# A change to a kernel

A Trainium2 kernel in raw Bass. Each change is traced through the code before it is run; then its result is given, and at the end why.

## The inputs

From the reference program:

~~~python
D_MODEL = 1024
BATCH = 1
SEQ = 1024
DEPTH = 1
D_MIX = 2 * D_MODEL
ATTN_WIDTH = D_MIX // 2
V_HEAD_DIM = 128
QK_HEAD_DIM = V_HEAD_DIM // 2
ATTN_HEADS = ATTN_WIDTH // V_HEAD_DIM
Q_WIDTH = ATTN_HEADS * 2 * QK_HEAD_DIM
K_WIDTH = ATTN_HEADS * 2 * QK_HEAD_DIM
V_WIDTH = ATTN_HEADS * V_HEAD_DIM
LRU_WIDTH = D_MIX - ATTN_WIDTH
LRU_BLOCKS = 8
LRU_BLOCK = LRU_WIDTH // LRU_BLOCKS
LRU_C = 8.0
CONV_WIDTH = 4
Q_BLOCK = 128
NORM_EPS = 1e-6
IN_SPLITS = (Q_WIDTH, K_WIDTH, V_WIDTH, ATTN_WIDTH, LRU_WIDTH, LRU_WIDTH)
D_IN_PROJ = sum(IN_SPLITS)
SPLIT_POINTS = tuple(int(v) for v in np.cumsum(IN_SPLITS)[:-1])
SSD_D_INNER = 1024
SSD_HEAD_DIM = 64
SSD_HEADS = SSD_D_INNER // SSD_HEAD_DIM
SSD_GROUPS = 2
SSD_STATE = 128
SSD_CONV = 4
SSD_CHUNK = 128
SSD_CONV_DIM = SSD_D_INNER + 2 * SSD_GROUPS * SSD_STATE
ATTN_HEAD_DIM = 128
ATTN_HEADS_PER_GROUP = 4
DILATED_GROUPS = ((128, 1), (512, 4), (2048, 16))
ATTN_WIDTH_2 = ATTN_HEADS_2 * ATTN_HEAD_DIM
EPS = 1e-6
def setup_inputs(seed=0):
    out = dict(first_inputs(seed))
    for name, value in second_inputs(seed + 1).items():
        if name != "x":
            out[name + "_2"] = value
    return out
def setup_inputs(seed=0):
    import zlib
    import numpy as np
    out = dict(_drawn_inputs(seed))
    spreads = {}
    factors = {'lambda_q1': 3.446,
     'lambda_q2': 8.0,
     'b_rgate': 8.0,
     'b_igate': 8.0,
     'b_ada_2': 3.487,
     'conv_b_2': 8.0,
     'd_skip_2': 8.0,
     'ssd_norm_w_2': 5.191,
     'q_norm_w_2': 8.0,
     'k_norm_w_2': 8.0,
     'pool_scale_2': 4.861}
    for name, (base, spread) in spreads.items():
        noise = np.random.default_rng([zlib.crc32(name.encode()), seed]).standard_normal(out[name].shape)
        drawn = base * np.exp(spread * noise) if base else spread * noise
        out[name] = __import__('jax').numpy.asarray(drawn.astype(out[name].dtype))
    for name, factor in factors.items():
        out[name] = (out[name] * factor).astype(out[name].dtype)
    return out
~~~

## The kernel

This version passes the check below. Parts that the changes do not touch are left out, as marked.

~~~python
import math
from contextlib import ExitStack
import concourse.bass as bass
import numpy as np
from concourse import mybir
F32 = mybir.dt.float32
F32R = mybir.dt.float32r
BF16 = mybir.dt.bfloat16
ALU = mybir.AluOpType
ACT = mybir.ActivationFunctionType
AX = mybir.AxisListType.X
ds = bass.ds
P = 128
D = 1024
T = 1024
KT = D // P
TT = T // P
# ... lines 18 to 38 left out
SO_0 = Z_0 + KT
DIL_HEADS = 12
DL_0 = SO_0 + 2 * KT
DL_ROUNDS = 4
DL_ROUND = 10
AO_0 = DL_0 + DL_ROUNDS * DL_ROUND
U_0 = AO_0 + 2 * KT
MX_0 = U_0 + KT
PO_0 = MX_0 + 2
# ... lines 48 to 56 left out
    at = 0
# ... lines 58 to 68 left out
class Count:
    def __init__(self, sem):
        self.sem, self.base, self.off, self.var, self.per = sem, 0, 0, None, 0
    def enter(self, var, per):
        self.base, self.off, self.var, self.per = self.base + self.off, 0, var, per
    def leave(self, rounds):
        assert self.off == self.per, (self.sem, self.off, self.per)
        self.base, self.off, self.var = self.base + self.per * rounds, 0, None
# ... lines 77 to 82 left out
    def settle(self, eng, ins):
        self.up(ins)
        eng.wait_ge(self.sem, self.value())
# ... lines 86 to 92 left out
    def at(name, kb, shape, dt=F32):
        size = 4 * int(np.prod(shape[1:]))
        assert kb * 1024 + size <= k.top, (name, kb, size)
        return nc.alloc_sbuf_tensor_at(name, shape, dt, offset=base + int(kb * 1024))[:]
    def sem(name):
        return ctx.enter_context(nc.semaphore(name))
    k.at, k.sem = at, sem
# ... lines 100 to 108 left out
    k.F = k.Y
    k.hhi = at("h_hi", k.H, [P, KT, T], F32R)
    k.hlo = at("h_lo", k.H + 32, [P, KT, T], F32R)
    k.bank = [ctx.enter_context(nc.psum_tensor(f"proj_bank{c}", [P, HALF], F32)) for c in range(2)]
    k.aux = ctx.enter_context(nc.psum_tensor("aux_banks", [P, 6, HALF], F32))
    k.ident = k.const[:, IDENT:IDENT + P]
# ... lines 115 to 124 left out
    k.s_hi = sem("slab_hi_made")
# ... lines 126 to 131 left out
    k.vstep, k.astep = Count(k.s_vstep), Count(k.s_astep)
    k.s_sum, k.s_var, k.s_col, k.s_spread = sem("norm_summed"), sem("norm_var"), sem("norm_rstd"), sem("norm_spread")
    k.s_normed, k.s_high, k.s_low = sem("normed"), sem("normed_high"), sem("normed_low")
    k.s_gates, k.s_mixed = sem("branch_gates"), sem("branch_mixed")
    k.s_x = [sem(f"x_loaded_{i}") for i in range(KT // X_TILES)]
    k.norms, k.splits, k.branches = 0, 0, 0
# ... lines 138 to 140 left out
    a, _ = PARAM_COLS[name]
    return k.par[:, a + i:a + i + n]
def param_dyn(k, name, i, step=1):
    a, _ = PARAM_COLS[name]
    return k.par[:, ds(i * step + a, 1)]
def begin(k, eng):
    if k.stage:
        eng.wait_ge(k.s_stage, 3 * k.stage)
def end(k, eng):
    eng.drain().then_inc(k.s_stage, 1)
def project(k, pe, slab, slot, chunk, bank, hi, lo, ks=range(KT), first=True, last=True, counts=True, ready=None):
# ... lines 152 to 160 left out
        mm = pe.matmul(bank, k.wlo[:, slot, wk, :], hi[:, xk, cols], start=False, stop=last and a == len(ks) - 1)
    if counts:
        mm.then_inc(k.s_proj, 1)
def weight_split(k, block):
    nc = k.nc
    @block.gpsimd
    def _(pool):
        def one(slab, slot, round_, reuse):
            pool.wait_ge(k.s_raw[slot], (round_ + 1) * 16)
            if reuse:
                pool.wait_ge(k.s_proj, slab * 2 - 2)
            pool.sem_inc(k.s_begun, 1)
            pool.tensor_copy(k.whi[:, slot], k.raw[:, slot]).then_inc(k.s_hi, 1)
            pool.wait_ge(k.s_hi, slab + 1)
            pool.tensor_tensor(k.wlo[:, slot], k.raw[:, slot], k.whi[:, slot].bitcast(F32), ALU.subtract).then_inc(k.s_split, 1)
# ... lines 176 to 214 left out
    def _(dve):
        begin(k, dve)
        dve.wait_ge(k.s_sum, n + 1)
        dve.tensor_scalar(k.stat, k.aux[:, bank0 + 1, 0:TT], 1.0 / feats, EPS, ALU.mult, ALU.add).then_inc(k.s_var, 1)
        dve.wait_ge(k.s_var, 2 * n + 2)
        dve.reciprocal(k.rstd, k.stat).then_inc(k.s_col, 1)
    @block.scalar
    def _(act):
        begin(k, act)
        act.wait_ge(k.s_var, 2 * n + 1)
        act.activation(k.stat, k.stat, ACT.Sqrt).then_inc(k.s_var, 1)
    return n + 1, k.aux[:, bank0:bank0 + 2, :].rearrange("p a b -> p (a b)")
def square_sum_stage(k, name, block, src, sq, ssum, loaded=None):
    s_sq, s_free = k.sem(f"{name}_squared"), k.sem(f"{name}_square_used")
    @block.scalar
    def _(act):
        begin(k, act)
        for t in range(KT):
            if loaded is not None:
                act.wait_ge(loaded[t // X_TILES], 16)
            if t >= 2:
                act.wait_ge(s_free, t - 1)
            act.activation(ssum if t == 0 else sq[:, t % 2], src(t), ACT.Square).then_inc(s_sq, 1)
        end(k, act)
    @block.vector
    def _(dve):
        begin(k, dve)
        dve.wait_ge(s_sq, 1)
        for t in range(1, KT):
            dve.wait_ge(s_sq, t + 1)
            ins = dve.tensor_tensor(ssum, ssum, sq[:, t % 2], ALU.add)
            ins.then_inc(s_free, 2 if t == 1 else 1)
            dve.wait_ge(s_free, t + 1)
        end(k, dve)
    @block.tensor
    def _(pe):
        begin(k, pe)
        end(k, pe)
    k.stage += 1
def norm_split_stage(k, block, src, ssum, gain, shift, tmp):
    spread, rb = rstd_stage(k, block, ssum, D, 0)
    done = k.splits * KT
# ... lines 257 to 259 left out
    def _(pe):
        end(k, pe)
    @block.vector
    def _(dve):
        dve.wait_ge(k.s_spread, spread)
        def low(t):
            dve.wait_ge(k.s_high, done + t + 1)
            hi = k.hhi[:, t, :].bitcast(F32)
            if shift is None:
                ins = dve.tensor_tensor(k.hlo[:, t, :], tmp[:, t % 2], hi, ALU.subtract)
            else:
                ins = dve.scalar_tensor_tensor(k.hlo[:, t, :], tmp[:, t % 2], shift(t), hi, ALU.add, ALU.subtract)
            ins.then_inc(k.s_low, 1)
# ... lines 273 to 281 left out
    def _(act):
        for t in range(KT):
            act.wait_ge(k.s_normed, done + t + 1)
            if shift is None:
                ins = act.activation(k.hhi[:, t, :], tmp[:, t % 2], ACT.Copy)
            else:
                ins = act.activation(k.hhi[:, t, :], tmp[:, t % 2], ACT.Identity, bias=shift(t))
            ins.then_inc(k.s_high, 1)
        end(k, act)
# ... lines 291 to 298 left out
    def _(sp):
        for i in range(KT // X_TILES):
            sp.dma_start(k.xt[:, i * X_TILES:(i + 1) * X_TILES], xT[i * X_TILES:(i + 1) * X_TILES].rearrange("k p t -> p k t")).then_inc(k.s_x[i], 16)
        load_slab(k, sp, wts, 0, 0, False)
        load_slab(k, sp, wts, 1, 1, False)
    @block.scalar
    def _(act):
        act.dma_start(k.par[:], params).then_inc(k.s_par, 16)
        act.dma_start(k.const[:], consts).then_inc(k.s_par, 16)
    @block.vector
    def _(dve):
        dve.memset(k.ones, 1.0).then_inc(k.s_ones, 1)
        dve.memset(k.one64[:], 1.0).then_inc(k.s_ones, 1)
def params_in(k, block):
    @block.vector
    def _(dve):
        dve.wait_ge(k.s_par, 32)
        dve.wait_ge(k.s_ones, 2)
def vectors_stage(k, block):
    tmp = k.at("setup_tmp", k.Y + 0.25, [P, 7, 8])
    k.s_vec, s_e = k.sem("vectors_made"), k.sem("vectors_exp")
    x, ab, e, relu, s, s2, p = (tmp[:, i] for i in range(7))
    @block.scalar
    def _(act):
        act.wait_ge(k.s_par, 32)
        act.activation(k.cond, param(k, "c", 0, 8), ACT.Silu).then_inc(s_e, 1)
        act.activation(ab, param(k, "lru_lam", 0, 8), ACT.Abs).then_inc(s_e, 1)
        act.wait_ge(s_e, 2)
        act.activation(e, ab, ACT.Exp, scale=-1.0).then_inc(s_e, 1)
    @block.vector
    def _(dve):
        dve.tensor_copy(k.mask.rearrange("p a b -> p (a b)"), k.const[:, IDENT:CAUSAL + P])
        dve.tensor_tensor(k.lamt[0:QK, 2:4], param(k, "lq", 0, 2)[0:QK], param(k, "lk", 0, 2)[0:QK], ALU.mult).then_inc(k.s_vec, 1)
        dve.tensor_scalar(k.subg, param(k, "subln_g"), 1.0 - LAM_INIT, None, ALU.mult)
        k.vstep.settle(dve, dve.tensor_scalar(relu, param(k, "lru_lam", 0, 8), -1.0, 0.0, ALU.mult, ALU.max))
        softplus_dve(k, dve, (s_e, 3), x, e, relu, s, s2, p)
        dve.tensor_scalar(k.cn, x, -8.0, None, ALU.mult)
        dve.tensor_scalar(k.ncn, x, 8.0, None, ALU.mult).then_inc(k.s_vec, 1)
        dve.wait_ge(k.s_vec, 2)
def lru_stage(k, block, wts, gate_w, ada_w):
# ... lines 339 to 346 left out
    s_evac, s_conv, s_gates, s_sig = k.sem("lru_evacuated"), k.sem("lru_conv_made"), k.sem("lru_gates"), k.sem("lru_sigmoids")
# ... lines 348 to 351 left out
    k.banks_read = (s_evac, 2 * LRU_SLABS + 2)
    EV, AD = 2, 6
    @block.sync
    def _(sp):
        with sp.Fori(0, LRU_BLOCKS) as n:
            for s in range(2):
                load_slab(k, sp, wts, n * 2 + (2 + s), s, True)
            for kt in range(KT):
                sp.wait_ge(s_ada_used, n * KT + (kt + 2))
                sp.dma_start(adaw[:, kt % 2], ada_w[ds(n, 1), kt].rearrange("a p m -> (a p) m")).then_inc(s_ada[kt % 2], 16)
# ... lines 362 to 423 left out
    def _(dve):
# ... lines 425 to 432 left out
        def columns(n):
            dve.wait_ge(s_col, n * 2 + 2)
            b0, _ = PARAM_COLS["b_ada"]
            ins = dve.tensor_tensor(k.mod_all[:, ds(n * AD, AD)], k.aux[:, 4, 0:AD], k.par[:, ds(n * AD + (b0 - AD), AD)], ALU.add)
            ins.then_inc(s_col, 1)
        with dve.Fori(0, LRU_BLOCKS) as n:
# ... lines 439 to 442 left out
            for tap in range(1, TAPS):
                a0, _ = PARAM_COLS["conv1_w"]
                ins = dve.scalar_tensor_tensor(xc[:], xpad[:, tap:tap + T], k.par[:, ds(n * TAPS + (a0 + tap), 1)], xc[:], ALU.mult, ALU.add)
# ... lines 446 to 449 left out
            for kt in range(KT):
# ... lines 451 to 453 left out
                else:
                    ins = dve.scalar_tensor_tensor(acc[:], adaw[:, kt % 2], k.cond[:, kt:kt + 1], acc[:], ALU.mult, ALU.add)
# ... lines 456 to 459 left out
            ins = dve.scalar_tensor_tensor(u[:], r[:], 1.0, u[:], ALU.add, ALU.mult)
# ... lines 461 to 463 left out
            ins = dve.tensor_tensor(g[:], g[:], r[:], ALU.mult)
# ... lines 465 to 476 left out
def attention_stage(k, block):
# ... lines 478 to 485 left out
    nmax, total, inv, lr = (k.small[:, 48 + 4 * i:50 + 4 * i] for i in range(4))
    mx = k.small[:, 64:66]
    score, turn, out = k.aux[:, 0:4, :], k.aux[:, 4, :], k.aux[:, 5, :]
    s_evac = k.sem("att_evacuated")
# ... lines 490 to 500 left out
    GROUPS = [-(-(i + 1) // 4) for i in range(TT)]
# ... lines 502 to 504 left out
    class Turns:
# ... lines 506 to 510 left out
        def done(self):
            return self.start + self.n
    def heads(eng, one):
# ... lines 514 to 519 left out
    def _(pe):
        pe.wait_ge(*k.banks_read)
        pe.sem_inc(s_evac, 2)
        def half(h, i):
            use = h * 8 + i
            pe.wait_ge(s_evac, use + 1)
            project(k, pe, h * 4 + (ATT_0 + i // 2), (i // 2) % 2, i % 2, k.bank[i % 2][:], k.hhi, k.hlo)
        def scores(h, par, i, step):
# ... lines 528 to 531 left out
            for c in range(2):
                rows = slice(c * QK, (c + 1) * QK)
# ... lines 534 to 563 left out
        def one(h, par, after, more):
            turns = Turns(h)
            for i in range(TT):
# ... lines 567 to 574 left out
                turned = turns.done()
# ... lines 576 to 592 left out
        first = Turns(0)
        first.start = 0
# ... lines 595 to 598 left out
        last = Turns(HEADS)
        last.start = uses(HEADS) - 2
# ... lines 601 to 605 left out
    def _(act):
# ... lines 607 to 609 left out
        def half(h, par, i):
            act.wait_ge(k.s_proj, h * 8 + (2 * ATT_0 + i + 1))
            cols = slice((i % 2) * HALF, (i % 2 + 1) * HALF)
            bank = k.bank[i % 2][:]
            if i // 2 == 3:
                ins = act.activation(k.y[:, ds(h, 1), cols].rearrange("p a b -> p (a b)"), bank, ACT.Silu)
            else:
                ins = act.activation((qt[:, par, cols], kt[:, par, cols], vt[:, cols])[i // 2], bank, ACT.Copy)
            ins.then_inc(s_evac, 1)
# ... lines 619 to 632 left out
        def one(h, par, after, more):
# ... lines 634 to 662 left out
    def _(dve):
# ... lines 664 to 682 left out
        def turned(turns):
# ... lines 684 to 695 left out
        def spread(turns, h, a):
# ... lines 697 to 699 left out
            ins = dve.scalar_tensor_tensor(o[:, cols], o[:, cols], k.subg, turn, ALU.mult, ALU.mult)
            ins.then_inc(s_turn_free, 1)
            dve.wait_ge(s_turn_free, turns.done() + 1)
            ins = dve.tensor_tensor(yt, yt, o[:, cols], ALU.mult)
            if a == 1:
                ins.then_inc(s_y, 1)
        def one(h, par, after, more):
            turns = Turns(h)
            for i in range(TT):
                step, nxt = (h * TT + (i + 1), i + 1) if i < TT - 1 else (h * TT + TT, 0)
# ... lines 710 to 726 left out
        first = Turns(0)
        first.start = 0
# ... lines 729 to 739 left out
        last = Turns(HEADS)
        last.start = uses(HEADS) - 2
# ... lines 742 to 747 left out
def out_project_stage(k, block):
# ... lines 749 to 753 left out
    s_hi, s_lo = k.sem("y_high"), k.sem("y_low")
    s_evac, s_added = k.sem("out1_evacuated"), k.sem("out1_added")
# ... lines 756 to 793 left out
def post_norm_stage(k, block, xT):
# ... lines 795 to 800 left out
    s_t, s_x1, s_sq, s_add = k.sem("post_normed"), k.sem("x1_made"), k.sem("x1_squares"), k.sem("x1_added")
    @block.tensor
    def _(pe):
        end(k, pe)
# ... lines 805 to 816 left out
    def _(dve):
        dve.wait_ge(k.s_spread, spread)
        def add(t):
# ... lines 820 to 835 left out
    def _(sp):
        with sp.Fori(LRU_SLABS // 2 + 1, N_SLABS // 2) as i:
            for q in range(2):
                load_slab(k, sp, wts, i * 2 + q, q, True)
        if N_SLABS % 2:
            load_slab(k, sp, wts, N_SLABS - 1, 0, True)
# ... lines 842 to 845 left out
    def _(dve):
        dve.scalar_tensor_tensor(k.gain1, k.mod[:, 8:16], 1.0, param(k, "norm1", 0, 8), ALU.add, ALU.mult).then_inc(s_gain, 1)
        dve.scalar_tensor_tensor(k.gain2, k.mod[:, 32:40], 1.0, param(k, "norm2", 0, 8), ALU.add, ALU.mult).then_inc(s_gain, 1)
        dve.wait_ge(s_gain, 2)
def ssd_norm_stage(k, block):
    F = k.F
    k.shi = k.at("ssd_y_hi", F + 48, [P, KT, T], F32R)
    k.slo = k.at("ssd_y_lo", F + 80, [P, KT, T], F32R)
    tmp = k.at("ssd_normed", F, [P, 2, T])
    GT = KT // 2
    s_var, s_root, s_col, s_b = (k.sem(f"ssd_norm_{n}") for n in ("var", "root", "rstd", "spread"))
    s_h, s_hi, k.s_slo = k.sem("ssd_normed"), k.sem("ssd_high"), k.sem("ssd_low")
    stat, rstd = k.small[:, 27:43], k.small[:, 100:116]
    @block.tensor
    def _(pe):
        begin(k, pe)
        pe.wait_ge(s_col, 1)
        for g in range(2):
            for j in range(TT):
                mm = pe.matmul(k.aux[:, 2 * g + j // 4, (j % 4) * P:(j % 4 + 1) * P],
                               rstd[:, g * TT + j:g * TT + j + 1].to_broadcast([P, P]), k.ident, start=True, stop=True)
            mm.then_inc(s_b, 1)
        end(k, pe)
    @block.scalar
    def _(act):
        begin(k, act)
        act.wait_ge(s_var, 1)
        act.activation(stat, stat, ACT.Sqrt).then_inc(s_root, 1)
        for t in range(KT):
            act.wait_ge(s_h, t + 1)
            act.activation(k.shi[:, t], tmp[:, t % 2], ACT.Copy).then_inc(s_hi, 1)
        end(k, act)
    @block.vector
    def _(dve):
# ... lines 880 to 883 left out
        def low(t):
            dve.wait_ge(s_hi, t + 1)
            dve.tensor_tensor(k.slo[:, t], tmp[:, t % 2], k.shi[:, t].bitcast(F32), ALU.subtract).then_inc(k.s_slo, 1)
# ... lines 887 to 898 left out
def ssd_inputs_stage(k, block):
    F = k.F
# ... lines 901 to 903 left out
    COLS = CHUNKS * SSD_HEADS
# ... lines 905 to 911 left out
    s_evac, s_conv, s_silu = k.sem("ssd_evacuated"), k.sem("ssd_convolved"), k.sem("ssd_silu")
# ... lines 913 to 919 left out
    sums, last = k.aux[:, 1, 0:COLS], k.aux[:, 2, 0:COLS]
# ... lines 921 to 946 left out
        pe.matmul(last, k.lastrow, cols_of(k.acol), start=True, stop=True).then_inc(s_cols, 1)
# ... lines 948 to 961 left out
        act.activation(e, e, ACT.Exp, scale=-1.0).then_inc(s_exp, 1)
# ... lines 963 to 989 left out
    def _(dve):
# ... lines 991 to 1000 left out
        with dve.Fori(0, CV_TILES // 2) as m:
            v.enter(m, 6)
            for b in range(2):
# ... lines 1004 to 1007 left out
                for t in range(1, TAPS):
                    ins = dve.scalar_tensor_tensor(cx[:, b], xpad[:, b, t:t + T], taps(t), cx[:, b], ALU.mult, ALU.add)
# ... lines 1010 to 1017 left out
        dve.tensor_tensor(cols_of(k.dlast), last, cols_of(k.acol), ALU.subtract).then_inc(s_diff, 1)
        end(k, dve)
    k.stage += 1
def ssd_mix_stage(k, block):
    F = k.F
# ... lines 1023 to 1034 left out
    s_ab, s_seg, s_exp, s_m = [k.sem(f"ssd_rows_loaded_{i}") for i in range(2)], k.sem("ssd_seg"), k.sem("ssd_seg_exp"), k.sem("ssd_m")
    s_diag, s_y = k.sem("ssd_diag"), k.sem("ssd_y_added")
    s_back, s_out = k.sem("ssd_y_turned"), k.sem("ssd_y_read")
# ... lines 1038 to 1043 stand in the diff
    def per_head(a, c, g):
        return a[:, c, g * GH:(g + 1) * GH].unsqueeze(2).broadcast_to([P, GH, SSD_P])
    heads_of = lambda a: a.rearrange("p (h e) -> p h e", h=GH)
    @block.tensor
    def _(pe):
        begin(k, pe)
        pe.sem_inc(s_z, 2)
        def z_half(g, i, pair, c):
            first = Z_0 + GT * g + pair
            pe.wait_ge(s_z, i * 4 + (2 * GT * g + 2 * pair + c + 1))
            project(k, pe, i * 2 + first, first % 2, c, k.bank[c][:], k.hhi, k.hlo)
        for g in range(2):
            ct, bt = k.cv[:, g, :], k.cv[:, 2 + g, :]
            def turn(c):
# ... lines 1058 to 1061 left out
                for f in range(4):
                    mm = pe.transpose(k.aux[:, c % 2, f * P:(f + 1) * P], k.cv[:, 4 + 4 * g + f, cols], k.ident)
# ... lines 1064 to 1110 left out
    def _(act):
        begin(k, act)
        def load(h, b):
            row = k.acd[ds(h, 1), :] if not isinstance(h, int) else k.acd[h:h + 1, :]
            act.dma_start(ab[:, b], row.broadcast_to([P, T])).then_inc(s_ab[b], 16)
# ... lines 1116 to 1118 left out
        def pair_of(g, i, pair, last=False):
# ... lines 1120 to 1125 left out
            for c in range(2):
                cols = slice(c * HALF, (c + 1) * HALF)
                act.wait_ge(k.s_proj, i * 4 + (2 * (Z_0 + GT * g + pair) + c + 1))
                dst = (k.cv[:, ds(i * 2 + g, 1), cols] if pair == 0 else szb[:, ds(i, 1), cols]).rearrange("p a b -> p (a b)")
# ... lines 1130 to 1144 left out
    def _(dve):
        begin(k, dve)
        dve.sem_inc(s_y, 2)
        for g in range(2):
# ... lines 1149 to 1163 left out
            for c in range(CHUNKS):
# ... lines 1165 to 1168 left out
                nxt = state[:, (c + 1) % 2]
# ... lines 1170 to 1174 left out
            with dve.Fori(0, GH // 2) as i:
# ... lines 1176 to 1188 left out
                for b in range(2):
                    h = i * 2 + (g * GH + b)
                    dve.wait_ge(s_diag, h + 1)
                    yh = ytok[:, :, ds(i * (2 * SSD_P) + b * SSD_P, SSD_P)]
                    dve.tensor_tensor(yh, yh, k.aux[:, b, :].rearrange("p (c e) -> p c e", c=CHUNKS), ALU.add).then_inc(s_y, 1)
            v.leave(GH // 2)
            for f in range(4):
                for a in range(2):
# ... lines 1197 to 1199 left out
                    dve.scalar_tensor_tensor(yt, yt, param(k, "d_skip", 4 * g + f), k.aux[:, a, :], ALU.mult, ALU.add).then_inc(s_out, 1)
                dve.wait_ge(s_out, g * 8 + 2 * f + 2)
                dve.wait_ge(s_z, 2 + 2 * (GT * g + f + 1))
                yt = k.cv[:, 4 + GT * g + f, :]
# ... lines 1204 to 1228 stand in the diff
        begin(k, act)
        with act.Fori(0, KT) as f:
            for c in range(2):
                act.wait_ge(k.s_proj, f * 4 + (2 * first + c + 1))
                act.wait_ge(k.s_mixed, f * 2 + (done + c + 1))
                act.activation(gate[:, c], k.bank[c][:], ACT.Sigmoid).then_inc(k.s_gates, 1)
        end(k, act)
# ... lines 1236 to 1241 stand in the diff
                dve.wait_ge(k.s_proj, f * 4 + (2 * first + c + 3))
                dve.wait_ge(k.s_gates, f * 2 + (done + c + 3))
                mt = mix[:, ds(f, 1), c * HALF:(c + 1) * HALF].rearrange("p a b -> p (a b)")
                if opens:
                    dve.tensor_tensor(mt, gate[:, c], out[:, c, :], ALU.mult).then_inc(k.s_mixed, 1)
                else:
                    v.settle(dve, dve.tensor_tensor(gate[:, c], gate[:, c], out[:, c, :], ALU.mult))
                    dve.tensor_tensor(mt, mt, gate[:, c], ALU.add).then_inc(k.s_mixed, 1)
        v.leave(KT)
        end(k, dve)
    k.stage += 1
DILATIONS = (1, 4, 16)
GROUPS = len(DILATIONS)
OUT_W = P + 2
# ... lines 1256 to 1258 left out
def spans(g, a):
    if g == 0:
        return [(a[:, 0:1, P:], slice(0, 1), slice(P, 2 * P)), (a[:, 1:, :], slice(1, TT), slice(0, 2 * P))]
    if g == 1:
# ... lines 1263 to 1269 stand in the diff
    sq = k.at("dil_squared", F + 72, [P, 2, T])
    p = k.at("dil_p", F + 80, [P, TT, 2 * P])
    pt = k.at("dil_p_turned", F + 88, [P, TT, 2 * P])
    oext = k.at("dil_out", F + 96, [P, GROUPS, TT, OUT_W])
    bias_in = k.at("dil_bias", F + 108.25, [P, GROUPS, 2 * P])
# ... lines 1275 to 1279 left out
    s_evac = k.sem("dil_evacuated")
    s_stat, s_var, s_root, s_col = (k.sem(f"dil_{n}") for n in ("summed", "var", "root", "rstd"))
    s_spread, s_norm = k.sem("dil_spread"), k.sem("dil_normed")
    s_vt, s_vtok = k.sem("dil_v_turned"), k.sem("dil_v_read")
    s_score, s_bias, s_max, s_exp = k.sem("dil_scored"), k.sem("dil_biased"), k.sem("dil_max_made"), k.sem("dil_exp")
    s_turn, s_pt = k.sem("dil_p_turns"), k.sem("dil_p_read")
# ... lines 1286 to 1306 stand in the diff
    def _(pe):
        begin(k, pe)
        def half(j, g, i):
            first = DL_0 + 3 * g + i // 2
            pe.wait_ge(s_evac, j * 18 + (6 * g + i + 1))
            project(k, pe, j * DL_ROUND + first, first % 2, i % 2, k.bank[i % 2][:], k.hhi, k.hlo)
        def statistics(j, g):
            pe.wait_ge(s_evac, j * 18 + (6 * g + 4 + 2))
# ... lines 1315 to 1319 left out
        def spread(j, g):
            pe.wait_ge(s_col, j * 3 + (g + 1))
            for b in range(2 * TT):
                mm = pe.matmul(spread_banks[:, b * P:(b + 1) * P], rstd[:, b:b + 1].to_broadcast([P, P]), k.ident, start=True, stop=True)
            mm.then_inc(s_spread, 1)
        def values(j, g):
            pe.wait_ge(s_evac, j * 18 + (6 * g + 6 + 2))
            pe.wait_ge(s_o, j * 3 + (g + 1))
# ... lines 1328 to 1330 left out
        def scores(j, g):
            pe.wait_ge(s_norm, j * 3 + (g + 1))
            before = blocks_before(g)
            for b in range(TT):
# ... lines 1335 to 1338 left out
                if g == GROUPS - 1 and b < 2:
                    mm.then_inc(k.s_proj, 1)
            mm.then_inc(s_score, 1)
        def turns(j, g):
            pe.wait_ge(s_exp, j * 3 * TT + (g + 1) * TT)
            before = blocks_before(g)
            for b in range(TT):
                if b in before:
                    pe.transpose(score[:, b, 0:P], p[:, b, 0:P], k.ident)
                mm = pe.transpose(score[:, b, P:], p[:, b, P:], k.ident)
            mm.then_inc(s_turn, 1)
# ... lines 1350 to 1355 stand in the diff
                    pe.matmul(out[:, b, :], pt[:, b, 0:P], vtok[:, g, (b - 1) * P:b * P], start=True, stop=False)
                mm = pe.matmul(out[:, b, :], pt[:, b, P:], vtok[:, g, b * P:(b + 1) * P], start=b not in before, stop=True)
            mm.then_inc(s_pv, 1)
        def one(j, g, more):
            scores(j, g)
            values(j, g)
# ... lines 1362 to 1367 stand in the diff
            product(j, g)
            if more:
                statistics(*after(j, g))
                half(*after(j, g), 4)
                spread(*after(j, g))
                half(*after(j, g), 5)
        for i in range(4):
            half(0, 0, i)
        statistics(0, 0)
        half(0, 0, 4)
        spread(0, 0)
        half(0, 0, 5)
        rounds(pe, one)
        end(k, pe)
    @block.scalar
    def _(act):
        begin(k, act)
        act.sem_inc(s_evac, 2)
        act.sem_inc(s_o, 1)
        def load_bias(j, g):
            act.dma_start(bias_in[:, g], bias[DL_ROUNDS * g + j] if isinstance(j, int) else bias[ds(j + DL_ROUNDS * g, 1)].rearrange("a p w -> (a p) w")).then_inc(s_bin[g], 16)
        def half(j, g, i):
# ... lines 1390 to 1402 left out
        def softmax(j, g):
            act.wait_ge(s_max, j * 3 + (g + 1))
            before = blocks_before(g)
            for b in range(TT):
                row = p[:, b, :] if b in before else p[:, b, P:]
                act.activation(row, row, ACT.Exp, bias=nmax[:, b:b + 1], accum_out=oext[:, g, b, P + 1:P + 2]).then_inc(s_exp, 1)
        def store(j, g):
            act.wait_ge(s_pv, j * 3 + (g + 1))
            act.activation(oext[:, g, :, 0:P], out, ACT.Copy).then_inc(s_o, 1)
            act.wait_ge(s_o, j * 3 + (g + 2))
            n = DL_ROUNDS * g + j
            rows = k.dild[n:n + 1] if isinstance(n, int) else k.dild[ds(n, 1)]
            if g == 0:
                act.dma_start(rows.rearrange("a (b p) w -> p (a b) w", p=P), oext[:, g]).then_inc(s_stored[g], 16)
            elif g == 1:
                by_residue = rows.rearrange("a (b p r) w -> r p (a b) w", p=P, r=DILATIONS[g])
                for r in range(DILATIONS[g]):
                    act.dma_start(by_residue[r], oext[:, g, 2 * r:2 * r + 2]).then_inc(s_stored[g], 16)
            else:
                by_half = rows.rearrange("a (i b s) w -> s (a i) b w", b=TT, s=2)
                for s in range(2):
                    act.dma_start(by_half[s], oext[s * 64:(s + 1) * 64, g]).then_inc(s_stored[g], 16)
        def one(j, g, more):
            nxt = after(j, g)
            if more:
                half(*nxt, 0)
# ... lines 1429 to 1442 stand in the diff
            half(0, 0, i)
# ... lines 1444 to 1452 stand in the diff
        begin(k, dve)
        dve.sem_inc(s_pt, 1)
        dve.sem_inc(s_bias, 1)
        for g in range(GROUPS):
            dve.sem_inc(s_stored[g], 1)
        def statistics(j, g):
            dve.wait_ge(s_stat, j * 3 + (g + 1))
            dve.tensor_scalar(stat, k.aux[:, 0, 0:2 * TT], 1.0 / P, EPS, ALU.mult, ALU.add).then_inc(s_var, 1)
            dve.wait_ge(s_root, j * 3 + (g + 1))
            dve.reciprocal(rstd, stat).then_inc(s_col, 1)
        def norm(j, g):
            dve.wait_ge(s_spread, j * 3 + (g + 1))
            for i, (a, w) in enumerate(((q, "q_norm"), (kk, "k_norm"))):
                ins = dve.scalar_tensor_tensor(a[:, g], a[:, g], param(k, w), spread_banks[:, i * T:(i + 1) * T], ALU.mult, ALU.mult)
            ins.then_inc(s_norm, 1)
        def values(j, g):
            dve.wait_ge(s_vt, j * 3 + (g + 1))
            dve.tensor_copy(vtok[:, g], k.aux[:, 4:6, :].rearrange("p a b -> p (a b)")).then_inc(s_vtok, 1)
        def softmax(j, g):
            dve.wait_ge(s_score, j * 3 + (g + 1))
            dve.wait_ge(s_bin[g], j * 16 + 16)
            dve.wait_ge(s_stored[g], j * (16 * STORES[g]) + 1)
            parts = list(zip(spans(g, score), spans(g, p)))
            for (s, blocks, cols), (x, _, _) in parts:
                w = cols.stop - cols.start
                n = s.shape[1]
                b = bias_in[:, g, cols].unsqueeze(1).broadcast_to([P, n, w])
                ins = dve.scalar_tensor_tensor(x, s, SCALE, b, ALU.mult, ALU.add)
            ins.then_inc(s_bias, 1)
            dve.wait_ge(s_bias, j * 3 + (g + 2))
            for x, blocks, _ in spans(g, p):
                ins = dve.tensor_reduce(oext[:, g, blocks, P], x, AX, ALU.max)
            v.settle(dve, ins)
            dve.tensor_scalar(nmax, oext[:, g, :, P], -1.0, None, ALU.mult).then_inc(s_max, 1)
        def turned(j, g):
            dve.wait_ge(s_turn, j * 3 + (g + 1))
            for (s, _, _), (x, _, _) in zip(spans(g, score), spans(g, pt)):
                ins = dve.tensor_copy(x, s)
            ins.then_inc(s_pt, 1)
# ... lines 1492 to 1497 stand in the diff
                norm(*after(j, g))
        statistics(0, 0)
        norm(0, 0)
# ... lines 1501 to 1575 stand in the diff
    F = k.F
    PAD = 16
    k.phi, k.plo = (k.at(f"pool_{n}", F + 32 + 32 * i, [P, KT, T], F32R) for i, n in enumerate(("hi", "lo")))
    u = k.at("pool_u", F + 96, [P, 2, PAD + T])
# ... lines 1580 to 1585 stand in the diff
        begin(k, pe)
        with pe.Fori(0, KT // 2) as m:
            for b in range(2):
                for c in range(2):
                    pe.wait_ge(s_u, m * 4 + (2 * b + c + 1))
                    project(k, pe, m * 2 + (U_0 + b), (U_0 + b) % 2, c, k.bank[c][:], k.hhi, k.hlo)
        end(k, pe)
    @block.scalar
    def _(act):
        begin(k, act)
        act.sem_inc(s_u, 2)
        def u_in(f):
            if f >= 2:
                act.wait_ge(s_diff, f - 1)
            for c in range(2):
                act.wait_ge(k.s_proj, 2 * U_0 + 2 * f + c + 1)
                act.activation(u[:, f % 2, PAD + c * HALF:PAD + (c + 1) * HALF], k.bank[c][:], ACT.Copy).then_inc(s_u, 1)
# ... lines 1603 to 1610 left out
    def _(dve):
        begin(k, dve)
        v.settle(dve, dve.memset(u[:, :, 0:PAD], 0.0))
        for f in range(KT):
# ... lines 1615 to 1620 left out
            for level in range(levels):
                step = 2 ** level
                at = 2 * step - 1
                dst = tmp[:, level % 2]
# ... lines 1625 to 1634 left out
def pool_mix_stage(k, block):
    s_mix = k.sem("pool_mixed")
    GT = 2
# ... lines 1638 to 1656 left out
    def _(act):
        begin(k, act)
        for i in range(KT // GT):
            act.wait_ge(s_mix, i + 1)
            for t in range(GT):
                f = GT * i + t
                for c in range(2):
                    act.activation(k.phi[:, f, c * HALF:(c + 1) * HALF], bank(f, c), ACT.Copy, scale=param(k, "pool_scale", f)).then_inc(k.s_phi, 1)
        end(k, act)
# ... lines 1666 to 1678 left out
def mixer_out_stage(k, block, mix):
    F = k.F
    k.x2 = k.at("x2", F + 32, [P, KT, T])
    k.ssum2, sq = k.at("x2_sum", F, [P, T]), k.at("x2_squared", F + 4, [P, T])
    s_hi, s_lo, s_x1, s_read = k.sem("mix_high"), k.sem("mix_low"), k.sem("x1_again"), k.sem("mixer_out_read")
    v = k.vstep
    @block.tensor
    def _(pe):
        begin(k, pe)
        with pe.Fori(0, KT // 2) as m:
            for b in range(2):
                for c in range(2):
                    pe.wait_ge(s_read, m * 4 + (2 * b + c + 1))
                    project(k, pe, m * 2 + (WO_0 + b), (WO_0 + b) % 2, c, k.bank[c][:], k.hhi, k.hlo, ready=(s_lo, 0))
        end(k, pe)
    @block.scalar
    def _(act):
        begin(k, act)
        for t in range(KT):
            act.dma_start(k.x2[:, t], k.x1d[t]).then_inc(s_x1, 16)
        for t in range(KT):
            act.activation(k.hhi[:, t], mix[:, t], ACT.Copy).then_inc(s_hi, 1)
        end(k, act)
# ... lines 1702 to 1724 left out
def ffn_stage(k, block, out):
    F = k.F
    fhi, flo = k.at("ffn_hi", F, [P, KT, T], F32R), k.at("ffn_lo", F + 64, [P, KT, T], F32R)
    act2 = k.at("ffn_relu_squared", F + 96, [P, 2, T])
    s_read, s_sq, s_hi, s_lo = k.sem("ffn_read"), k.sem("ffn_squared"), k.sem("ffn_high"), k.sem("ffn_low")
# ... lines 1730 to 1775 left out
    def _(dve):
        begin(k, dve)
        dve.sem_inc(s_lo, 2)
        with dve.Fori(0, FF_QUARTERS) as r:
            def low(f):
                dve.wait_ge(s_hi, r * KT + (f + 1))
                dve.tensor_tensor(flo[:, f], act2[:, f % 2], fhi[:, f].bitcast(F32), ALU.subtract).then_inc(s_lo, 1)
# ... lines 1783 to 1797 left out
    def _(sp):
        for f in range(KT):
            sp.wait_ge(s_x2, 2 + 2 * KT * (FF_QUARTERS - 1) + 2 * f + 2)
            sp.dma_start(out[:, f], k.x2[:, f]).then_inc(s_out, 16)
        sp.wait_ge(s_out, 16 * KT)
    k.stage += 1
STOP = "full"
def build(nc, ins, out, scratch):
    with ExitStack() as ctx:
        k = make_core(nc, ctx)
        xT, wts, params, consts, gate_w, ada_w, bias = ins
        k.x1d, k.mixd, k.acd, k.dild = scratch
        k.s_spill = k.sem("x1_stored")
        block = ctx.enter_context(nc.Block())
# ... lines 1812 to 1829 left out
        ssd_mix_stage(k, block)
        if STOP == "mix": return dump(k, block, k.cv[:, 4:12], out)
# ... lines 1832 to 1849 stand in the diff
        tmp = k.at("norm2_tmp", k.F + 8, [P, 2, T])
        norm_split_stage(k, block, lambda t: k.x2[:, t], k.ssum2, lambda t: k.gain2[:, t:t + 1], lambda t: k.mod[:, 24 + t:25 + t], tmp)
        ffn_stage(k, block, out)
def dump(k, block, view, out, view2=None, out2=None):
    s_out = k.sem("out_written")
    @block.sync
    def _(sp):
        begin(k, sp)
        sp.dma_start(out, view).then_inc(s_out, 16)
        if view2 is not None:
            sp.dma_start(out2, view2).then_inc(s_out, 16)
        sp.wait_ge(s_out, 16 if view2 is None else 32)
def slab(w, r0, c0, cols=P):
    part = w[r0:r0 + D, c0:c0 + cols]
    part = np.pad(part, ((0, D - part.shape[0]), (0, P - part.shape[1])))
    return part.reshape(KT, P, P).transpose(1, 0, 2)
def pack(i):
    w1, w2 = i["w_in"][0], i["w_in_2"][0]
    at_z, at_x, at_b, at_c, at_dt, at_q, at_k, at_v, at_u, at_g = 0, 1024, 2048, 2304, 2560, 2576, 4112, 5648, 7184, 8208
    tiles = lambda w, r0, c0: [slab(w, r0, c0 + t * P) for t in range(KT)]
# ... lines 1870 to 1898 left out
    rows = lambda a: np.pad(a.reshape(-1, 1), ((0, P - a.size), (0, 0)))
# ... lines 1900 to 1908 left out
    gate = np.stack([i["w_rgate"][0], i["w_igate"][0]], 2).transpose(1, 0, 2, 3)
# ... lines 1910 to 1912 left out
def constants():
    a, b = np.arange(P)[:, None], np.arange(P)[None, :]
    last = np.broadcast_to(a == P - 1, (P, P))
    return np.concatenate([np.eye(P), np.where(b <= a, 0.0, NEG), a <= b, last, 1.0 / np.broadcast_to(np.arange(1, N_CONST - INV + 1), (P, N_CONST - INV))], 1).astype(np.float32)
def dilated_bias():
    base = 2.0 ** (-8.0 / 8)
    more = 2.0 ** (-8.0 / 16)
# ... lines 1920 to 1946 left out
~~~

## The check

Each version is built for the chip and then run in the instruction-level simulator with its race detector on. The run must end, and the outputs must be finite and agree with the reference within bounds. A version can fail by a data race, a semaphore race, a deadlock, NaN or inf, wrong values, a read of memory that it has not written, or a refusal by the build. The simulator fills memory that was never written with NaN and refuses most reads of bytes that still belong to an earlier tile.

## Change 1, to the kernel above

~~~diff
--- before.py
+++ after.py
@@ -1038,6 +1038,7 @@
     szb = k.at("ssd_silu_z", F + 68, [P, 2, T])
     sq = k.at("ssd_y_squared", F + 52, [P, 4, T])
     s_z, s_gated, s_sq, s_gsum = k.sem("ssd_z_made"), k.sem("ssd_gated"), k.sem("ssd_squares"), k.sem("ssd_squares_summed")
+    k.banks_read = (s_z, 2 * KT + 2)
     GT = KT // 2
     k.gsum = k.aux[:, 5, 0:2 * TT]
     v = k.vstep
@@ -1204,25 +1205,33 @@
                 dve.tensor_tensor(yt, yt, k.cv[:, g + f, :] if f % 2 == 0 else szb[:, f // 2], ALU.mult).then_inc(s_gated, 1)
         end(k, dve)
     k.stage += 1
-def gated_out_stage(k, block, first, hi, lo, tiles, mix, gate, opens=False, ready=None):
+def open_gates(k, block, first):
+    @block.tensor
+    def _(pe):
+        pe.wait_ge(*k.banks_read)
+        if k.branches == 0:
+            pe.sem_inc(k.s_gates, 2)
+            pe.sem_inc(k.s_mixed, 2)
+        for c in range(2):
+            project(k, pe, first, first % 2, c, k.bank[c][:], k.hhi, k.hlo)
+def gated_out_stage(k, block, first, hi, lo, tiles, mix, gate, ready, opens=False, prior=None):
     out = k.aux[:, 4:6, :]
     done = 2 * KT * k.branches
     k.branches += 1
+    k.banks_read = (k.s_gates, done + 2 * KT + 2)
     v = k.vstep
     @block.tensor
     def _(pe):
-        if ready is None:
-            begin(k, pe)
-        if opens:
-            pe.sem_inc(k.s_gates, 2)
-            pe.sem_inc(k.s_mixed, 2)
-        with pe.Fori(0, KT) as f:
-            for c in range(2):
-                pe.wait_ge(k.s_gates, f * 2 + (done + c + 1))
-                project(k, pe, f * 2 + first, first % 2, c, k.bank[c][:], k.hhi, k.hlo)
+        def outputs(f):
             for c in range(2):
                 pe.wait_ge(k.s_mixed, f * 2 + (done + c + 1))
                 project(k, pe, f * 2 + (first + 1), (first + 1) % 2, c, out[:, c, :], hi, lo, range(tiles), ready=ready)
+        with pe.Fori(0, KT - 1) as f:
+            outputs(f)
+            for c in range(2):
+                pe.wait_ge(k.s_gates, f * 2 + (done + c + 3))
+                project(k, pe, f * 2 + (first + 2), first % 2, c, k.bank[c][:], k.hhi, k.hlo)
+        outputs(KT - 1)
         end(k, pe)
     @block.scalar
     def _(act):
@@ -1236,6 +1245,8 @@
     @block.vector
     def _(dve):
         begin(k, dve)
+        if prior is not None:
+            dve.wait_ge(*prior)
         with dve.Fori(0, KT) as f:
             v.enter(f, 0 if opens else 2)
             for c in range(2):
@@ -1263,7 +1274,7 @@
         pairs = a.rearrange("p (r b) w -> p r b w", b=2)
         return [(pairs[:, :, 0, P:], slice(0, TT, 2), slice(P, 2 * P)), (pairs[:, :, 1, :], slice(1, TT, 2), slice(0, 2 * P))]
     return [(a[:, :, P:], slice(0, TT), slice(P, 2 * P))]
-def dilated_stage(k, block, bias):
+def dilated_stage(k, block, bias, mix):
     F = k.F
     q, kk, vtok = (k.at(f"dil_{n}", F + 32 + 12 * i, [P, GROUPS, T]) for i, n in enumerate(("q", "k", "v")))
     vt = k.at("dil_v_features", F + 68, [P, T])
@@ -1286,21 +1297,34 @@
     s_pv, s_o = k.sem("dil_product"), k.sem("dil_out_read")
     s_bin, s_stored = [k.sem(f"dil_bias_loaded_{g}") for g in range(GROUPS)], [k.sem(f"dil_stored_{g}") for g in range(GROUPS)]
     STORES = (1, 4, 2)
+    k.s_stored, k.stores = s_stored, STORES
+    k.heads = k.at("dil_heads", F, [P, DL_ROUNDS, T])
+    k.rows = k.at("dil_rows", F + 16, [P, GROUPS, TT, OUT_W])
+    k.rows_small = k.at("dil_rows_small", F + 28.25, [P, 9 * TT])
+    k.turned = k.aux[:, 4:6, :].rearrange("p a b -> p (a b)")
+    k.s_crows, k.s_cdist, k.s_cexp = k.sem("dil_rows_loaded"), k.sem("dil_from_max"), k.sem("dil_factors")
+    k.s_csum, k.s_cturn = k.sem("dil_summed_over"), k.sem("dil_summed_turned")
+    s_head, s_kept = k.sem("dil_head_in_place"), k.sem("mix_stored")
+    k.banks_read = (s_evac, 6 * DIL_HEADS + 2)
     SCALE = P ** -0.5
     v = k.vstep
     def after(j, g):
         return (j, g + 1) if g + 1 < GROUPS else (j + 1, 0)
     def rounds(eng, one):
-        with eng.Fori(0, DL_ROUNDS - 1) as j:
+        for g in range(GROUPS):
+            one(0, g, True)
+        with eng.Fori(0, DL_ROUNDS - 2) as m:
             if eng is k.nc.vector:
-                v.enter(j, GROUPS * PER_HEAD)
+                v.enter(m, STEPS)
             for g in range(GROUPS):
-                one(j, g, True)
+                one(m + 1, g, True)
         if eng is k.nc.vector:
-            v.leave(DL_ROUNDS - 1)
+            v.leave(DL_ROUNDS - 2)
         for g in range(GROUPS):
             one(DL_ROUNDS - 1, g, g + 1 < GROUPS)
-    PER_HEAD = 1
+    def combines(j, g):
+        return g == GROUPS - 1 and not (isinstance(j, int) and j == 0)
+    STEPS = GROUPS + 7
     def head(j, g):
         return j * GROUPS + g
     @block.tensor
@@ -1350,6 +1374,8 @@
         def product(j, g):
             pe.wait_ge(s_vtok, j * 3 + (g + 1))
             pe.wait_ge(s_pt, j * 3 + (g + 2))
+            if combines(j, g):
+                pe.wait_ge(s_head, j + 0)
             before = blocks_before(g)
             for b in range(TT):
                 if b in before:
@@ -1362,6 +1388,10 @@
             if more:
                 for i in range(3):
                     half(*after(j, g), i)
+            if combines(j, g):
+                pe.wait_ge(k.s_csum, j + 0)
+                pe.wait_ge(s_vtok, j * 3 + (g + 1))
+                combine_turn(k, pe)
             turns(j, g)
             if more:
                 half(*after(j, g), 3)
@@ -1429,14 +1459,26 @@
             softmax(j, g)
             if not (isinstance(j, int) and j == DL_ROUNDS - 1):
                 load_bias(j + 1, g)
+            if combines(j, g):
+                combine_factors(k, act, j + 0)
             if more:
-                for i in (1, 2, 3):
+                for i in (1, 2):
                     half(*nxt, i)
+            if combines(j, g):
+                act.wait_ge(k.s_cturn, j + 0)
+                dst = k.heads[:, j - 1] if isinstance(j, int) else k.heads[:, ds(j - 1, 1)].rearrange("p a b -> p (a b)")
+                act.activation(dst, k.turned, ACT.Copy).then_inc(s_head, 1)
+            if more:
+                half(*nxt, 3)
             store(j, g)
+            if g == 1 and not (isinstance(j, int) and j == 0):
+                combine_load(k, act, j - 1)
             if more:
                 root(*nxt)
                 half(*nxt, 4)
                 half(*nxt, 5)
+        for t in range(KT):
+            act.dma_start(k.mixd[t], mix[:, t]).then_inc(s_kept, 16)
         for g in range(GROUPS):
             load_bias(0, g)
         for i in range(4):
@@ -1444,9 +1486,8 @@
         root(0, 0)
         half(0, 0, 4)
         half(0, 0, 5)
+        act.wait_ge(s_kept, 16 * KT)
         rounds(act, one)
-        for g in range(GROUPS):
-            act.wait_ge(s_stored[g], 16 * STORES[g] * DL_ROUNDS + 1)
         end(k, act)
     @block.vector
     def _(dve):
@@ -1492,6 +1533,8 @@
         def one(j, g, more):
             softmax(j, g)
             values(j, g)
+            if combines(j, g):
+                combine_math(k, dve, (k.s_crows, j * 48), (k.s_cexp, j + 0))
             turned(j, g)
             if more:
                 statistics(*after(j, g))
@@ -1501,75 +1544,71 @@
         rounds(dve, one)
         end(k, dve)
     k.stage += 1
-def combine_stage(k, block):
+def combine_math(k, dve, loaded, factors):
+    rows, v = k.rows, k.vstep
+    by_token = rows.rearrange("p g b w -> p b g w")
+    mx, den, inv = (k.rows_small[:, i * TT:(i + 1) * TT] for i in range(3))
+    e, es = (k.rows_small[:, (3 + 3 * i) * TT:(6 + 3 * i) * TT].rearrange("p (b g) -> p b g", g=GROUPS) for i in range(2))
+    dve.wait_ge(*loaded)
+    v.settle(dve, dve.tensor_reduce(mx, by_token[:, :, :, P], AX, ALU.max))
+    dve.tensor_tensor(e, by_token[:, :, :, P], mx.unsqueeze(2).broadcast_to([P, TT, GROUPS]), ALU.subtract).then_inc(k.s_cdist, 1)
+    dve.wait_ge(*factors)
+    v.settle(dve, dve.tensor_tensor(es, e, by_token[:, :, :, P + 1], ALU.mult))
+    v.settle(dve, dve.tensor_reduce(den, es, AX, ALU.add))
+    v.settle(dve, dve.reciprocal(inv, den))
+    v.settle(dve, dve.tensor_tensor(e, e, inv.unsqueeze(2).broadcast_to([P, TT, GROUPS]), ALU.mult))
+    for g in range(GROUPS):
+        ins = dve.tensor_tensor(rows[:, g, :, 0:P], rows[:, g, :, 0:P], e[:, :, g:g + 1].broadcast_to([P, TT, P]), ALU.mult)
+    v.settle(dve, ins)
+    v.settle(dve, dve.tensor_tensor(rows[:, 0, :, 0:P], rows[:, 0, :, 0:P], rows[:, 1, :, 0:P], ALU.add))
+    dve.tensor_tensor(rows[:, 0, :, 0:P], rows[:, 0, :, 0:P], rows[:, 2, :, 0:P], ALU.add).then_inc(k.s_csum, 1)
+def combine_turn(k, pe):
+    for b in range(TT):
+        mm = pe.transpose(k.turned[:, b * P:(b + 1) * P], k.rows[:, 0, b, 0:P], k.ident)
+    mm.then_inc(k.s_cturn, 1)
+def combine_load(k, act, j):
+    for g in range(GROUPS):
+        act.wait_ge(k.s_stored[g], j * (16 * k.stores[g]) + (16 * k.stores[g] + 1))
+        n = DL_ROUNDS * g + j
+        rows = k.dild[n:n + 1] if isinstance(n, int) else k.dild[ds(n, 1)]
+        act.dma_start(k.rows[:, g], rows.rearrange("a (b p) w -> p (a b) w", p=P)).then_inc(k.s_crows, 16)
+def combine_factors(k, act, n):
+    e = k.rows_small[:, 3 * TT:6 * TT]
+    act.wait_ge(k.s_cdist, n)
+    act.activation(e, e, ACT.Exp).then_inc(k.s_cexp, 1)
+def combine_stage(k, block, mix):
     F = k.F
     k.ahi, k.alo = (k.at(f"dil_{n}", F + 32 + 16 * i, [P, DL_ROUNDS, T], F32R) for i, n in enumerate(("hi", "lo")))
-    rows = k.at("dil_rows", F + 64, [P, 2, GROUPS, TT, OUT_W])
-    o = k.at("dil_sum", F + 88.5, [P, TT, P])
-    part = k.at("dil_part", F + 92.5, [P, TT, P])
-    mx, den, inv = (k.at(f"dil_all_{n}", F + 96.5 + 0.25 * i, [P, TT]) for i, n in enumerate(("max", "sum", "inv")))
-    e, es = (k.at(n, F + 97.5 + 0.25 * i, [P, TT, GROUPS]) for i, n in enumerate(("dil_factor", "dil_factor_sum")))
-    s_in, s_e = [k.sem(f"dil_rows_loaded_{i}") for i in range(2)], k.sem("dil_factors")
-    s_d, s_o, s_t = k.sem("dil_from_max"), k.sem("dil_summed_over"), k.sem("dil_summed_turned")
     s_hi, k.s_alo = k.sem("dil_high"), k.sem("dil_low")
-    v = k.vstep
-    turn = k.aux[:, 0:2, :].rearrange("p a b -> p (a b)")
+    k.s_mix_in = k.sem("mix_again")
+    last = DL_ROUNDS - 1
+    parts = lambda t: k.heads[:, t] if t < last else k.turned
     @block.tensor
     def _(pe):
-        begin(k, pe)
-        for j in range(DL_ROUNDS):
-            pe.wait_ge(s_o, j + 1)
-            if j:
-                pe.wait_ge(k.s_alo, j)
-            for b in range(TT):
-                mm = pe.transpose(turn[:, b * P:(b + 1) * P], o[:, b, :], k.ident)
-            mm.then_inc(s_t, 1)
+        pe.wait_ge(k.s_csum, DL_ROUNDS)
+        combine_turn(k, pe)
         end(k, pe)
     @block.scalar
     def _(act):
         begin(k, act)
-        def load(j):
-            for g in range(GROUPS):
-                act.dma_start(rows[:, j % 2, g], k.dild[DL_ROUNDS * g + j].rearrange("(b p) w -> p b w", p=P)).then_inc(s_in[j % 2], 16)
-        load(0)
-        load(1)
-        for j in range(DL_ROUNDS):
-            act.wait_ge(s_d, j + 1)
-            act.activation(e, e, ACT.Exp).then_inc(s_e, 1)
-            act.wait_ge(s_t, j + 1)
-            act.activation(k.ahi[:, j], turn, ACT.Copy).then_inc(s_hi, 1)
-            if j + 2 < DL_ROUNDS:
-                act.wait_ge(s_o, j + 1)
-                load(j + 2)
+        combine_load(k, act, last)
+        for t in range(DL_ROUNDS):
+            if t == last:
+                combine_factors(k, act, DL_ROUNDS)
+                act.wait_ge(k.s_cturn, DL_ROUNDS)
+            act.activation(k.ahi[:, t], parts(t), ACT.Copy).then_inc(s_hi, 1)
+        act.wait_ge(k.s_alo, last)
+        for t in range(KT):
+            act.dma_start(mix[:, t], k.mixd[t]).then_inc(k.s_mix_in, 16)
         end(k, act)
     @block.vector
     def _(dve):
         begin(k, dve)
-        def low(j):
-            dve.wait_ge(s_hi, j + 1)
-            dve.tensor_tensor(k.alo[:, j], turn, k.ahi[:, j].bitcast(F32), ALU.subtract).then_inc(k.s_alo, 1)
-        for j in range(DL_ROUNDS):
-            dve.wait_ge(s_in[j % 2], 16 * GROUPS * (j // 2 + 1))
-            by_token = rows[:, j % 2].rearrange("p g b w -> p b g w")
-            v.settle(dve, dve.tensor_reduce(mx, by_token[:, :, :, P], AX, ALU.max))
-            dve.tensor_tensor(e, by_token[:, :, :, P], mx.unsqueeze(2).broadcast_to([P, TT, GROUPS]), ALU.subtract).then_inc(s_d, 1)
-            dve.wait_ge(s_e, j + 1)
-            v.settle(dve, dve.tensor_tensor(es, e, by_token[:, :, :, P + 1], ALU.mult))
-            v.settle(dve, dve.tensor_reduce(den, es, AX, ALU.add))
-            v.settle(dve, dve.reciprocal(inv, den))
-            v.settle(dve, dve.tensor_tensor(e, e, inv.unsqueeze(2).broadcast_to([P, TT, GROUPS]), ALU.mult))
-            if j:
-                dve.wait_ge(s_t, j)
-            for g in range(GROUPS):
-                w = e[:, :, g:g + 1].broadcast_to([P, TT, P])
-                v.settle(dve, dve.tensor_tensor(o if g == 0 else part, rows[:, j % 2, g, :, 0:P], w, ALU.mult))
-                if g:
-                    ins = dve.tensor_tensor(o, o, part, ALU.add)
-                    if g < GROUPS - 1:
-                        v.settle(dve, ins)
-            ins.then_inc(s_o, 1)
-            dve.wait_ge(s_o, j + 1)
-            low(j)
+        for t in range(DL_ROUNDS):
+            if t == last:
+                combine_math(k, dve, (k.s_crows, 48 * DL_ROUNDS), (k.s_cexp, DL_ROUNDS))
+            dve.wait_ge(s_hi, t + 1)
+            dve.tensor_tensor(k.alo[:, t], parts(t), k.ahi[:, t].bitcast(F32), ALU.subtract).then_inc(k.s_alo, 1)
         end(k, dve)
     k.stage += 1
 def pool_stage(k, block):
@@ -1580,6 +1619,7 @@
     tmp = k.at("pool_tmp", F + 104.25, [P, 2, PAD + T])
     k.s_phi, k.s_plo = k.sem("pool_high"), k.sem("pool_low")
     s_u, s_diff = k.sem("pool_u_in"), k.sem("pool_diff")
+    k.banks_read = (s_u, 2 * KT + 2)
     v = k.vstep
     @block.tensor
     def _(pe):
@@ -1832,18 +1872,21 @@
         ssd_norm_stage(k, block)
         mix = k.at("ssd_mix", k.F, [P, KT, T])
         gate = k.at("ssd_gate", k.F + 32, [P, 2, HALF])
-        gated_out_stage(k, block, SO_0, k.shi, k.slo, KT, mix, gate, True, ready=(k.s_slo, 0))
+        open_gates(k, block, SO_0)
+        gated_out_stage(k, block, SO_0, k.shi, k.slo, KT, mix, gate, (k.s_slo, 0), opens=True)
         if STOP == "ssd": return dump(k, block, mix, out)
-        dilated_stage(k, block, bias)
-        combine_stage(k, block)
+        dilated_stage(k, block, bias, mix)
+        open_gates(k, block, AO_0)
+        combine_stage(k, block, mix)
         if STOP == "dil": return dump(k, block, k.ahi.bitcast(F32), out[:, 0:4], k.alo.bitcast(F32), out[:, 4:8])
         gate = k.at("dil_gate", k.F + 101, [P, 2, HALF])
-        gated_out_stage(k, block, AO_0, k.ahi, k.alo, DL_ROUNDS, mix, gate, ready=(k.s_alo, 0))
+        gated_out_stage(k, block, AO_0, k.ahi, k.alo, DL_ROUNDS, mix, gate, (k.s_alo, 0), prior=(k.s_mix_in, 16 * KT))
         if STOP == "att2": return dump(k, block, mix, out)
         pool_stage(k, block)
         pool_mix_stage(k, block)
+        open_gates(k, block, PO_0)
         gate = k.at("pool_gate", k.F + 96, [P, 2, HALF])
-        gated_out_stage(k, block, PO_0, k.phi, k.plo, KT, mix, gate, ready=(k.s_plo, KT, 2 * KT))
+        gated_out_stage(k, block, PO_0, k.phi, k.plo, KT, mix, gate, (k.s_plo, KT, 2 * KT))
         if STOP == "pool": return dump(k, block, mix, out)
         mixer_out_stage(k, block, mix)
         if STOP == "x2": return dump(k, block, k.x2, out)
~~~

### Trace

1. Hunks in order.
 - `ssd_mix_stage`: names `banks_read = (s_z, 18)`.
 - `open_gates`: new PE block, projects the first gate slab into `k.bank[0..1]`.
 - `gated_out_stage`: PE order rotated, PE `begin` gone, `prior` wait on DVE.
 - `dilated_stage`: new buffers at F..F+28.5 over `mix`, `k.turned = k.aux[:, 4:6, :]`, round 0 peeled, combine of head j-1 folded into round j, `mix` saved to `mixd`.
 - `combine_stage`: only the last head remains, splits into `ahi`/`alo`, reloads `mix`.
 - `pool_stage` sets `banks_read`. `build` places `open_gates` calls.

2. Space at F. `dil_heads` is 4*1024*4 = 16384 B, so F..F+16. `dil_rows` is 3*8*130*4 = 12480 B, ending at F+28.19. `dil_rows_small` starts at F+28.25 and takes 288 B. All sit inside `mix` (F..F+32) and below `q` at F+32. Nothing overlaps a live tile except `mix`.

3. Is `mix` saved before it is overwritten? Activation issues eight DMAs incrementing `s_kept`, then `act.wait_ge(s_kept, 16 * KT)` = 128 before `rounds`. The first writer of `rows` is `combine_load`, issued by that queue inside rounds. DVE touches `rows_small` only after `s_crows`. That wait closes it.

4. DVE counts. Each `softmax` settles once, three per round. `combine_math` settles mx, es, den, inv, e, the weighted rows and the first add: 7. `STEPS = GROUPS + 7` = 10, which meets the assert in `leave`. The loop has DL_ROUNDS-2 = 2 trips, j = 1 and 2; round 0 and round 3 are static. The count agrees.

5. Row loads. At g=1 of round j, `combine_load(j-1)` waits `s_stored[g] >= 16*S*j + 1`. For j=1 that is 17, 65, 33. Could round j's own stores on groups 0 and 1 fill it falsely? DVE `softmax(j, g)` waited for `j * (16 * STORES[g]) + 1` before the store of (j, g) could be reached, so the old store had already landed. Group 2 has no newer store. `s_crows` gains 48 per load: 48, 96, 144, and 192 in `combine_stage`, matching `48 * DL_ROUNDS`. Each next load follows Activation's `cturn >= j`, which follows `csum`, so `rows` is free and full totals are awaited.

6. Deadlock in round j, g=2? PE: scores, values, halves 0 to 2, wait `csum >= j`, turn, turns, half 3, product. Activation: half 0, softmax, factors (`cdist >= j`), halves 1 and 2, `cturn >= j`, head copy, half 3, store. DVE: softmax, values, combine_math, turned. `cdist` needs only the loads and PE's values; `cexp` precedes Activation's half 1; PE half 2 needs only half 0 evacuated; `csum` then frees PE. Product waits `s_head >= j`, supplied before Activation's half 3. With j=3, `more` is false and the same order holds. No cycle appears.

7. PSUM banks 4 and 5 inside a round: values land there, DVE copies them out, and PE waits `s_vtok` before `combine_turn`. The product waits `s_head`, so Activation has read `turned` first. Inside the rounds every reuse is guarded.

8. `combine_stage` reload. Activation waits `s_alo >= 3`, by which time heads 0 to 2 have been read by both engines, and `cturn >= 4` means `rows` is finished with. The DMAs back into `mix` are safe, and DVE later waits `s_mix_in >= 128` through `prior`. That holds.

9. Removed waits: the end-of-stage `s_stored` waits protected `oext` (F+96..F+108.2) from `dil_gate` at F+101. `combine_load(last)` waits `64*S + 1` for every group before Activation's `end`, so all stores have landed.

10. PE leaves `combine_stage` with `combine_turn` into aux 4:6, guarded by `csum >= 4`, then `end`. The readers of that data are `act.activation(k.ahi[:, t], parts(t), ...)` for t=3, after `cturn >= 4`, and DVE's `tensor_tensor(k.alo[:, t], parts(t), ...)`, after `s_hi >= 4`. Who keeps PE off aux 4:6 until both have read?

11. The next PE code is `gated_out_stage` for AO_0, without `begin`. `outputs(0)` first does `pe.wait_ge(k.s_mixed, done + c + 1)`. Here `branches` was 1, so `done` = 16 and the wait is for 17. `s_mixed` holds 2 from `open_gates` plus 16 from the SSD branch = 18, so it passes at once. Then `project(..., out[:, c, :], hi, lo, range(4), ready=(k.s_alo, 0))` writes `out = k.aux[:, 4:6, :]`, the very banks of `turned`.

12. Does `ready` close it? The wait inside `project` is in left-out lines. The pair `(sem, 0)`, with one `s_alo` increment per tile, reads as a per-tile wait `>= tile + 1`. DVE increments `s_alo` for t=0,1,2 before its final `combine_math`, so `s_alo` is 3 whenever `csum` is 4. The matmuls of tiles 0 to 2, starting with `start=True` on aux bank 4, are thus free to run right after the transposes. Only tile 3 waits for 4. If instead the hidden line awaited all tiles first, the reads would be ordered.

13. Does weight arrival delay it? Slab AO_0+1 is in the other slot from AO_0; its predecessor there was the last dilated slab, consumed long before, so it may be ready. Anyway a delay is not an order with Activation's or DVE's read. The Trainium skill's page on PSUM says a TensorE write beside a ScalarE or VectorE read in one bank and quadrant raises a collision, and that it must be guarded by semaphore.

14. Was this covered before? The old `turn` was aux 0:2, disjoint from `out` at 4:6, so skipping PE's `begin` was harmless there. Moving the turned sum to 4:6 created the overlap.

15. Other branches. SSD: `open_gates` awaits `s_z >= 18`, all 16 z evacuations. In the rotated loop the next gate waits `f*2 + done + c + 3`, the read of gate f; slabs run first, first+1, first+2 in order. For the pool branch `s_u >= 18` frees the banks after `u`; whether `pool_mix_stage` uses `k.bank` is left out.

16. Weighing: the counts, loads and reload hold. The unordered access is PE's first output projection of the dilated branch into aux bank 4 against the last head's reads of `k.turned` by Activation and DVE. Only a hidden all-tiles wait in `project` would close it. The forecast is a data race on PSUM.

Verdict before the run: it fails with a data race (chance of passing: 14 in 100).

### Result

The version failed with a data race.

~~~text
PsumBankConflict: PSUM bank conflict (core 0): PE WRITE(aux_banks) and the earlier Activation READ(aux_banks) both use PSUM bank 6, partitions 0-31, and nothing orders them: the earlier instruction is Activation instruction #836 and engine PE is only synchronized with Activation instructions through #835.
Prior Instruction I-10329 : ACT Activation wait:S[dil_summed_turned]>=4 out=[dt.float32r@dil_hi_10300_set+3072:[[4096, 128], [1, 1024]]] in=[dt.float32@aux_banks_set+2048:[[3072, 128], [1, 1024]], 0, 1, 0] func=ActivationFunctionType.Copy  update:S[dil_high]++1
Current Instruction I-10389 :  PE Matmult wait:S[dil_low]>=1 out=[dt.float32@aux_banks_set+2048:[[3072, 128], [1, 512]]] in=[dt.float32r@dil_hi_10300_set:[[4096, 128], [1, 512]], dt.float32r@slab_hi_50_set:[[2048, 128], [1, 128]]] start_tensor_calc=True stop_tensor_calc=False tile_size=(128, 128) tile_position=(0, 0) 
~~~

## Trying a fix

Steps 10 to 12 found it. Bank 6 is `aux` index 4, and Activation #836 is its `dil_hi` copy of tile 3, awaiting `dil_summed_turned` >= 4. The PE matmul awaits only `dil_low` >= 1. PE needs `k.s_alo` >= 4 before leaving `combine_stage`; DVE's last increment follows both reads.

~~~diff
--- before.py
+++ after.py
@@ -1588,4 +1588,5 @@
         pe.wait_ge(k.s_csum, DL_ROUNDS)
         combine_turn(k, pe)
+        pe.wait_ge(k.s_alo, DL_ROUNDS)
         end(k, pe)
     @block.scalar
~~~

The fourth `k.s_alo` increment comes from DVE's own read of `k.turned`, which waited for `s_hi` >= 4, so both reads precede PE's output matmuls. No cycle arises: PE has already issued the transposes that Activation awaits, and the gate projections stand earlier. No count or space changes. The remaining risk is a second fault hidden behind this one, in the reload of `mix` or in the pool branch, where some lines are left out. Chance of passing: 86 in 100.

The patched version passed the check.

The run confirms that one wait on `k.s_alo` for 4 orders the last head's reads before PE's output matmuls, and that no second fault fails the check; the patched version was not run on a chip. It cures the fault. No overlap that was safe is given up: every output matmul writes the banks that are still being read, and the gate projections still come earlier. The same wait could stand at the start of the AO_0 output projection.

## Why change 1 failed

The deciding rule comes from the message and from the Trainium skill's page on PSUM: accesses to one bank and quadrant by two engines need a semaphore between them.

Before the change, `turn` lay in `k.aux[:, 0:2, :]`, apart from the output banks `k.aux[:, 4:6, :]`, so a wait on tile 0's count was enough for the first matmul.

On a chip, unguarded, the matmul can overwrite the sum or collide with the read, giving wrong data and an error status (not run).

The trace in hindsight. The forecast was right. Steps 10, 11 and 14 decided it and hold: the last head's readers of `k.turned`, the `s_mixed` wait of 17 met by 18, and the move of the turned sum from aux 0:2 to 4:6.

Recounted: 12480 and 288 bytes, 3+7=10 settles against `STEPS`, store waits 17, 65 and 33, row loads 48 to 192, and `64*S + 1` for the last load all agree with the code.

Step 12 rested on left-out lines of `project`, guessing a wait of tile + 1; the printed `S[dil_low]>=1` settles that for tile 0. Step 13's slab timing is a guess the case does not need. Step 7 depends on the dilated stage's `out` banks, which are not printed. The patched version passed with one added wait, so the check found no fault behind this one.

To carry over. When a change moves an intermediate into PSUM banks that the next stage's matmul output uses, and that stage's PE code skips the stage barrier, check that PE's first write waits for the last reader on every engine. A wait on an early tile's count does not cover a later tile's read.
